# A change to a kernel

A Trainium2 kernel in raw Bass. Each change is traced through the code before it is run; then its result is given, and at the end why.

## The inputs

From the reference program:

~~~python
D_MODEL = 1024
BATCH = 1
SEQ = 256
DEPTH = 2
HEAD_DIM = 64
DIL_PAIRS = ((128, 1), (512, 4), (2048, 16))
N_DIL_GROUPS = len(DIL_PAIRS)
DIL_HEADS_PER_GROUP = 4
DIL_HEADS = N_DIL_GROUPS * DIL_HEADS_PER_GROUP
SB_HEADS = 4
DIL_WIDTH = DIL_HEADS * HEAD_DIM
SB_WIDTH = SB_HEADS * HEAD_DIM
DIL_OUT_WIDTH = DIL_HEADS_PER_GROUP * HEAD_DIM
N_BRANCHES = 2
IN_COLS = 3 * DIL_WIDTH + 3 * SB_WIDTH + N_BRANCHES * D_MODEL
D_FF = 2816
CONV_WIDTH = 3
ROPE_THETA = 500000.0
ROPE_DIM = HEAD_DIM // 4
Q_BLOCK = 128
NORM_EPS = 1e-5
MAX_POS_OFFSET = 4096
MASK_VALUE = -1e30
CHUNK = 64
N_MEM = 256
EPS = 1e-6
NEG_INF = -1e30
H_A = 8
DH_A = 64
D_LAT = 128
H_IDX = 8
DH_IDX = 64
TOPK_MAX = 256
H_B = 4
DH_B = 64
H_C = 16
H_C_KV = 2
G_C = H_C // H_C_KV
DH_C = 64
WINDOW = 128
WIN_CHUNKS = WINDOW // CHUNK
BAND = (WIN_CHUNKS + 1) * CHUNK
H_X = 4
DH_X = 64
D_FF_2 = 4 * D_MODEL
N_BUCKETS = 32
MAX_DIST = 1024
H_BIAS = H_A + H_B + H_C
N_EVEN = (DEPTH + 1) // 2
N_ODD = DEPTH // 2
def setup_inputs(seed=0):
    out = dict(first_inputs(seed))
    for name, value in second_inputs(seed + 1).items():
        if name != "x":
            out[name + "_2"] = value
    return out
def setup_inputs(seed=0):
    import zlib
    import numpy as np
    out = dict(_drawn_inputs(seed))
    spreads = {}
    factors = {'od_sinks_2': 8.0}
    for name, (base, spread) in spreads.items():
        noise = np.random.default_rng([zlib.crc32(name.encode()), seed]).standard_normal(out[name].shape)
        drawn = base * np.exp(spread * noise) if base else spread * noise
        out[name] = __import__('jax').numpy.asarray(drawn.astype(out[name].dtype))
    for name, factor in factors.items():
        out[name] = (out[name] * factor).astype(out[name].dtype)
    return out
~~~

## The kernel

This version passes the check below. Parts that the changes do not touch are left out, as marked.

~~~python
from contextlib import ExitStack
import concourse.bass as bass
import numpy as np
from concourse import mybir
F32 = mybir.dt.float32
F32R = mybir.dt.float32r
BF16 = mybir.dt.bfloat16
I32 = mybir.dt.int32
ALU = mybir.AluOpType
ACT = mybir.ActivationFunctionType
AX = mybir.AxisListType
P = 128
# ... lines 13 to 17 left out
HD = 64
# ... lines 19 to 48 left out
SCALE = HD ** -0.5
# ... lines 50 to 59 left out
C_ID, C_SBM, C_ADM, C_HOT, C_INV, C_ONE, C_TRI = 0, 128, 512, 768, 1280, 1288, 1416
# ... lines 61 to 165 left out
def build_network(nc, a, out):
    plan = Plan()
    at = 0
# ... lines 169 to 225 left out
    with ExitStack() as ctx:
# ... lines 227 to 242 left out
        work = sb("work", [P, 4608])
# ... lines 244 to 258 left out
        ps = ctx.enter_context(nc.psum_tensor("ps", [P, 8, 512], F32))
        band_dram = nc.dram_tensor("band", [NBIAS, BAND_SKEW * (PITCH + 1) + PITCH], F32, kind="Internal").ap()
        ident = cst[:, C_ID:C_ID + P]
# ... lines 262 to 269 left out
        cand = region[:, 7040:7296], work[:, 2560:2816]
        up_a, up_as, up_b = (work[:, 512 * i:512 * i + 512] for i in range(3))
        rstd_row = work[:, 1536:1536 + SEQ]
        low_part = work[:, 4096:4608]
        cv = work[:, 2048:2560]
        sl = work[:, 2560:3072]
        ut = work[:, 3072:3584]
        junk = work[:, 3072:4096]
        junk2 = qT[:, 0:8, :].rearrange("p b n -> p (b n)")
        junk_act = work[:, 0:2048].rearrange("p (i n) -> p i n", i=4)
        ystep = work[:, 2048:4096].rearrange("p (t n) -> p t n", t=TT)
        rt = work[:, 0:1536].rearrange("p (i t h d) -> p i t h d", i=4, t=TT, h=24)
        turned_in = o_nat[:].rearrange("p t (k n) -> p (t k) n", n=SEQ)
        sum_rows = work[:, 1024:1024 + 2 * P]
        band_rows = gain_b[0:NBIAS, 0:BAND_W]
        uk_nat = work[:, 0:512].rearrange("p (b n) -> p b n", b=4)
        ukT = work[:, 512:1024].rearrange("p (b n) -> p b n", b=4)
        uv = work[:, 1024:1536]
        kdup = work[:, 1536:2048]
# ... lines 289 to 355 left out
        at_x = sem("at_x")
        at_joint = sem("at_joint")
        at_ya = sem("at_ya")
        at_yd = sem("at_yd")
        at_o = sem("at_o")
# ... lines 361 to 438 left out
        def dilated_units():
            us = []
            for qt in range(TT):
                nk = P * (qt + 1)
                for h in range(HG):
                    parts, pv = [], []
                    for g in range(NG):
# ... lines 446 to 448 left out
                        pv += [proj[:, s, 1536 + i * HD:1536 + i * HD + HD] for s in range(qt + 1)]
# ... lines 450 to 474 left out
        def dsa_heads():
            hs = []
            for i in range(HA):
                b = half(i)
                hs.append((lambda qt, i=i, b=b: qT[b:b + 64, 8 + i // 2, qt * P:qt * P + P],
                           lambda nk, i=i, b=b: qT[b:b + 64, 12 + i // 2, 0:nk], causal, band_of(i),
                           lambda s, i=i: proj[:, s, HD * i:HD * i + HD], 2 * HB + i, out_beside(i), True))
            return hs
        def odd_heads():
            hs = []
            for i in range(HC):
                b, kv = half(i), i // 8
                hs.append((lambda qt, i=i, b=b: qT[b:b + 64, i // 2, qt * P:qt * P + P],
                           lambda nk, kv=kv, b=b: qT[b:b + 64, 8 + kv, 0:nk], causal, band_of(i),
                           lambda s, kv=kv: proj[:, s, 1152 + HD * kv:1152 + HD * kv + HD], i, out_columns(i), False))
            return hs
        def cross_heads():
            hs = []
            for i in range(HX):
                b = half(i)
                hs.append((lambda qt, i=i, b=b: qT[b:b + 64, i // 2, qt * P:qt * P + P],
                           lambda nk, i=i, b=b: qT[b:b + 64, 2 + i // 2, 0:nk], lambda qt: SEQ, lambda qt, nk: None,
                           lambda s, i=i: kvn[:, s, 256 + HD * i:256 + HD * i + HD], i, lambda qt, i=i: (6 + qt, P * (i // 2)), False))
            return hs
        stages = []
        for l in range(DEPTH):
            stages.append((("dil", l), dilated_units()))
        for l in range(DEPTH):
            if l % 2 == 0:
                heads = even_heads() + dsa_heads()
            else:
                heads = odd_heads()
            us = [head_unit(qt, *h) for j in range(0, len(heads), 2) for qt in range(TT) for h in heads[j:j + 2]]
            stages.append((("even" if l % 2 == 0 else "odd", l), us))
            stages.append((("cross", l), [head_unit(qt, *h) for qt in range(TT) for h in cross_heads()]))
        first_unit, n_units = {}, 0
        units_of = {}
        for k, us in stages:
            for d in us:
                d["wide"] = us[-1]["w"] > SEQ
                d["narrow"] = d["wide"] and d["w"] < 512
                d["deep"] = k[0] == "cross"
# ... lines 517 to 522 stand in the diff
            n_units += len(us)
        copied_by = []
        n_copies = {"dve": 0, "act": 0}
        for k, us in stages:
            for i, d in enumerate(us):
                if d["wide"]:
# ... lines 529 to 536 stand in the diff
        low_by_pool = sorted([2 * plan.jobs["w1", l, 1][0] + h for l in range(DEPTH) for h in range(2)] +
                             [2 * plan.jobs["wo", l][0] + 1 for l in range(DEPTH)] + [2 * plan.jobs["w1", l, 0][0] for l in range(DEPTH)])
        def wait_lo(eng, m):
            if m in low_by_pool:
                eng.wait_ge(lo_pool, low_by_pool.index(m) + 1)
            else:
                eng.wait_ge(lo_done, m + 1 - sum(k < m for k in low_by_pool))
        def wait_copied(eng, u):
            by, n = copied_by[u]
            eng.wait_ge(at_yd if by == "dve" else at_ya, n)
        x_after, total = {}, 0
        for key in [k for l in range(DEPTH) for k in (("mix", l), ("ffn", l))] + [("final", 0)] + \
                [k for l in range(DEPTH) for k in (("y2", l), ("yx", l), ("ym", l))]:
            total += 2 * TT if key[0] in ("yx", "final") else 3 if key[0] in ("y2", "ym") else 2
            x_after[key] = total
        def x_count(what, l=0):
            return x_after[what, l]
        by_columns = [k for l in range(DEPTH) for k in (("pa", l), ("down", l, NFB - 1))]
        by_columns += [("w2", l, NMB - 1) for l in range(DEPTH)]
        def wait_product(eng, key, tt, c=1):
            if c == 0 and key in by_columns:
                eng.wait_ge(cols_out, TT * by_columns.index(key) + tt + 1)
            else:
                eng.wait_ge(pe_out, 4 * plan.jobs[key][-1] + 3 + tt)
        def wait_cross_out(eng, l, tt, c):
            if tt == c == 1:
                eng.wait_ge(pe_out, 4 * plan.jobs["wo", l][0] + 4)
            else:
                eng.wait_ge(wo_out, 3 * l + 2 * tt + c + 1)
        def gate_bank(c, tt):
            return ((7, 6), (5, 4), (7, 5), (7, 7))[c][tt]
        def gates_taken(l, c, tt):
            return TT * (NGC * l + c) + tt + 1
        def heads_split(i, last):
            return {4: 15, 5: 15, 6: 15, 7: last}.get(i, 10 + i)
        def wait_turned(eng, n, f=1):
            eng.wait_ge(pe_out, 4 * n + 3 + f)
# ... lines 574 to 597 left out
        def sbk(h):
            return work[:, 3072 + 384 * h:3072 + 384 * (h + 1)]
        def sba(h):
            return work[:, 1536 + 384 * h:1536 + 384 * (h + 1)]
        def sbh(h):
            return mhi[:].rearrange("p b n -> p (b n)")[:, 384 * h:384 * (h + 1)]
        def sbl(h):
            return mlo[:].rearrange("p b n -> p (b n)")[:, 384 * h:384 * (h + 1)]
        def sbz(h):
            return work[:, 384 * h:384 * (h + 1)]
        def kdup2(tt, kv):
            return kdup[:, (2 * tt + kv) * P:(2 * tt + kv + 1) * P]
        def step_of(first, u, d):
            if d["pair"] is not None:
                at = 768 * (d["pair"] % 4) + d["at"]
                return work[:, at:at + d["w"]]
            at = first + (384 * (u % 4) if d["narrow"] else 768 * (u % 2) if d["wide"] else SEQ * (u % 4))
            return work[:, at:at + d["w"]]
        def slot_free(i):
            return 0 if i < 4 else 2 if i == 4 else i - 1
        def scores_of(u, d):
            if d["narrow"]:
                return ps[:, u % 4, 0:d["w"]]
            if d["wide"]:
                return ps[:, 2 * (u % 2):2 * (u % 2) + 2, :].rearrange("p b n -> p (b n)")[:, 0:d["w"]]
            if d["deep"]:
                return ps[:, d["bank"], 0:d["w"]]
            if d["pair"] is not None:
                wide_banks = (6, 2) if d["pair"] < 5 else (7, 3) if d["pair"] < 7 else (3, 6)
                return ps[:, (wide_banks if d["qt"] else (0, 1))[u % 2], 0:d["w"]]
            if d["columns"]:
                return ps[:, ((0, 1), (7, 3))[u // 2 % 2][u % 2], 0:d["w"]]
            return ps[:, u % 2, 0:d["w"]]
        def scores_pair(d):
            return ps[:, d["bank"]:d["bank"] + 2, 0:SEQ]
        def turned(u, d):
            if d["narrow"]:
                return scores_of(u, d)
            if d["wide"]:
                return ps[:, 4:6, :].rearrange("p b n -> p (b n)")[:, 0:d["w"]]
            if d["joint"]:
# ... lines 639 to 649 stand in the diff
                at = 3072 + (384 * (u % 4) if d["narrow"] else 768 * (u % 2))
                return work[:, at:at + d["w"]]
            at = 3072 + 512 * (u // 2 % 3)
            if d["joint"]:
                at = 3072 + 3 * P * d["pair"]
# ... lines 655 to 660 stand in the diff
            return work[:, at:at + d["w"]]
        def bank_of(key):
            if key[0] == "qk2" and key[2] in (2, 3):
                return 2
            if key[0] == "qkx" and key[2] == 2:
                return 5
            if key[0] == "ox":
                return 2 + key[2]
            if key[0] == "y1" and key[2] == "b":
                return 6
            if key[0] == "o2" and key[1] % 2 and key[2] < 2:
                return (2, 0)[key[2]]
            if key[0] == "o2" and key[1] % 2 == 0 and key[2] >= 2:
                return (6, 2)[key[2] - 2]
            if key[0] == "xm":
                return ((4, 5, 0, 1), (0, 1, 2, 3))[key[2]][key[3]]
            if key[0] == "xx":
                return (4, 5, 0, 1)[key[2]]
            return 4 + plan.groups[key] % 2
        def odd_heads_at(g):
            return o_nat[:, g // 2, 512 * (g % 2):512 * (g % 2) + 512]
        def odd_spread(g):
            at = (1024, 2560)[g % 2]
            return work[:, at:at + 512]
        def dsa_heads_at(g):
            return o_nat[:, g, 0:512]
        def dsa_spread_at(g):
            return work[:, 768 * g:768 * g + 512]
        def pair_free(s):
            return 0 if s < 4 else 8 if s == 4 else 4 * (s - 1)
        def dsa_slots(g):
            return slice(2 * HB + 4 * g, 2 * HB + 4 * g + 4)
        def index_banks(key):
            _, _, qt, g = key
            t = qt * (HA // 2) + g
            return bank_of(key), (6, 7, 6, 7, 6, 7, 7, 0)[t]
# ... lines 697 to 706 left out
        def group_ready(eng, key):
            eng.wait_ge(pe_grp, plan.groups[key] + 1)
        @block.sync
        def _(sp):
            x_src = a["x"][0].rearrange("(t p) d -> p t d", p=P)
            first, second = plan.chunks[0][2], plan.chunks[1][2]
            h = HALF
            sp.dma_start(raw[:, 0, 0:512], first[:, 0:512]).then_inc(first_block_in, 16)
            sp.dma_start(turned_in[:, 1:4, :], a["x_turned"][:, 1:4, :]).then_inc(x_mid_turned_in, 16)
            sp.dma_start(raw[:, 0, 512:h], first[:, 512:h]).then_inc(first_half_in, 16)
            sp.dma_start(raw[:, 0, h:CH], first[:, h:CH]).then_inc(landed[0], 16)
# ... lines 718 to 721 left out
            for n in range(2, NCH):
# ... lines 723 to 725 left out
                if n == RAW + 2:
# ... lines 727 to 729 left out
                    sp.dma_start(work[0:NBUCKET, 3840:3840 + NBIAS], a["rel_bias_table_2"]).then_inc(rows_in, 16)
                    sp.dma_start(ident, a["cst"][:, C_ID:C_ID + P]).then_inc(ident_in, 16)
# ... lines 732 to 748 left out
        def _(pool):
# ... lines 750 to 780 left out
            def spread_shares(l):
                pool.wait_ge(share_ready, l + 1)
                nc.gpsimd.tensor_copy(spread.rearrange("p (t h d) -> p t h d", t=TT, h=HG), rden[:, :, 0:HG].unsqueeze(3).to_broadcast([P, TT, HG, HD])
# ... lines 784 to 832 left out
            for l in range(DEPTH):
# ... lines 834 to 837 left out
                if l % 2 == 0:
# ... lines 839 to 843 left out
                    def spread_shares(g):
                        pool.wait_ge(dsa_weights, 2 * (l // 2) + g + 1)
                        pool.wait_ge(at_x, first_unit["even", l] + 4 * (5 + g))
                        nc.gpsimd.tensor_copy(dsa_spread_at(g).rearrange("p (t h d) -> p t h d", t=TT, h=HG),
                                              rden[:, :, dsa_slots(g)].unsqueeze(3).to_broadcast([P, TT, HG, HD])).then_inc(dsa_spread, 1)
# ... lines 849 to 856 left out
                else:
                    n_odd = HG * (l // 2)
                    def spread_weights(g):
# ... lines 860 to 862 left out
                        nc.gpsimd.tensor_copy(odd_spread(g).rearrange("p (t h d) -> p t h d", t=TT, h=HG),
                                              rden[:, :, HG * g:HG * g + HG].unsqueeze(3).to_broadcast([P, TT, HG, HD])).then_inc(shares_spread, 1)
                    spread_weights(0)
                    spread_weights(1)
                    for g in range(2):
                        blk = slice(2 * g, 2 * g + 2)
# ... lines 869 to 872 left out
                for k, key in enumerate(("y2", "yx", "ym")):
# ... lines 874 to 878 left out
                    if key == "yx":
# ... lines 880 to 882 left out
                        for tt in range(TT):
                            pool.wait_ge(cross_weights, TT * l + tt + 1)
                            nc.gpsimd.tensor_copy(cross_spread_at(tt).rearrange("p (h d) -> p h d", h=HX),
                                                  rden[:, tt, 0:HX].unsqueeze(2).to_broadcast([P, HX, HD])).then_inc(cross_spread, 1)
# ... lines 887 to 904 left out
        def _(pe):
            def half_chunk(n, h, hi, lo, k0, outs, first, final, stream=None, at=(0, 0), middle=None):
# ... lines 907 to 914 left out
                if 0 < m < HL:
                    for tt in range(TT):
                        for k in range(kh):
                            kx, rows_ = k0 + h * kh + k, slice(tt * P, tt * P + P)
                            for c0, w, bank in outs[tt]:
                                for a_part in (hi, lo):
                                    nc.tensor.matmul(ps[:, bank, 0:w], a_part[:, kx, rows_], wh[:, k, c0:c0 + w],
                                                     start=first and h == 0 and k == 0 and a_part is hi, stop=False)
                    wait_lo(pe, m)
                    for tt in range(TT):
                        for k in range(kh):
                            kx, rows_ = k0 + h * kh + k, slice(tt * P, tt * P + P)
                            for c0, w, bank in outs[tt]:
                                mm = nc.tensor.matmul(ps[:, bank, 0:w], hi[:, kx, rows_], wl[:, k, c0:c0 + w], start=False,
# ... lines 929 to 933 left out
                for tt in range(TT):
                    rows_ = slice(tt * P, tt * P + P)
                    for k in range(kh):
                        kx = k0 + h * kh + k
                        for c0, w, bank in outs[tt]:
                            o = ps[:, bank, at[tt]:at[tt] + w]
                            nc.tensor.matmul(o, hi[:, kx, rows_], wh[:, k, c0:c0 + w], start=first and h == 0 and k == 0 and (tt == 0 or at[1] == 0),
# ... lines 941 to 943 left out
                        for c0, w, bank in outs[tt]:
                            o = ps[:, bank, at[tt]:at[tt] + w]
                            nc.tensor.matmul(o, hi[:, kx, rows_], wl[:, k, c0:c0 + w], start=False, stop=False)
                        for c0, w, bank in outs[tt]:
                            o = ps[:, bank, at[tt]:at[tt] + w]
                            mm = nc.tensor.matmul(o, lo[:, kx, rows_], wh[:, k, c0:c0 + w], start=False,
# ... lines 950 to 955 left out
            def turned_half(n, h, bank0, stream=None):
# ... lines 957 to 965 left out
                for k0 in range(0, kh, step):
                    if stream and k0:
                        stream["need"](place(2 * h + 1))
                    for f in range(2):
                        both, top = ps[:, bank0 + f, :], ps[:, bank0 + f, 0:SEQ]
                        w = slice(f * P, f * P + P)
# ... lines 972 to 1006 left out
            def spread_row(key, l):
                pe.wait_ge(rstd_ready, rs_count[key, l])
                for tt in range(TT):
                    i = NORM[key, l]
                    mm = nc.tensor.transpose(ps[:, 0, tt * P:tt * P + P], rstd[:, i, tt:tt + 1].to_broadcast([P, P]), ident)
# ... lines 1012 to 1022 left out
            def column_chunk(n, hi, lo, k0, bank, first, inside=None, last=None):
                for c in range(2):
                    for h in range(2):
# ... lines 1026 to 1029 left out
                        for tt in range(TT):
                            xh, xl = (t[:, k0 + h, tt * P:tt * P + P] for t in (hi, lo))
                            o = ps[:, bank(tt, c), :]
                            nc.tensor.matmul(o, xh, wh, start=first and h == 0, stop=False)
# ... lines 1034 to 1061 left out
            def tall_job(key, hi, lo, k0, bank, first, final, between=None, stream=None, inside=None, last=None):
                ids = plan.jobs[key]
                for j, i in enumerate(ids):
# ... lines 1065 to 1067 left out
                    if key in by_columns and i == ids[-1]:
                        column_chunk(i, hi, lo, k0 + 2 * j, bank, first and j == 0, inside, last)
                        continue
                    outs = [[(0, 512, bank(tt, 0)), (512, 512, bank(tt, 1))] for tt in range(TT)]
                    for h in range(2):
                        half_chunk(i, h, hi, lo, k0 + 2 * j, outs, first and j == 0, final and j == len(ids) - 1, stream)
# ... lines 1074 to 1085 left out
            def turn_blocks(key, srcs):
                bank = group_bank(key)
                for j, src in enumerate(srcs):
                    mm = nc.tensor.transpose(bank[:, j * P:j * P + P], src, ident)
# ... lines 1090 to 1122 left out
                return dict(turn_to=turn_to, need=need, place=gs.index, ahead=ahead)
            def x_half(n):
                return lambda h: pe.wait_ge(x_ready, n - 1 + h)
            def x_quarters(n):
                return lambda g: pe.wait_ge(x_ready, n - 2 + min(g, 2))
            def attention_steps(key):
                us, u0 = units_of[key], first_unit[key]
                wide_units = us[-1]["w"] > SEQ
                def scores(i):
                    pair = [(u0 + i + j, us[i + j]) for j in range(2)]
                    if pair[0][1]["deep"]:
                        if i == 6:
                            pe.wait_ge(at_e, u0 + 2)
                    elif pair[0][1]["columns"]:
                        pe.wait_ge(at_t, u0 + max(i - 2, 0))
                    elif pair[0][1]["narrow"]:
                        if u0:
                            pe.wait_ge(at_t, u0)
                    elif u0 + i:
                        pe.wait_ge(at_t, u0 + i)
                        if wide_units and i == 4:
                            wait_copied(pe, u0 + 2)
                            wait_copied(pe, u0 + 3)
                    for (c0, n, q, k), (c1, _, q1, k1) in zip(pair[0][1]["parts"], pair[1][1]["parts"]):
                        m0 = nc.tensor.matmul(scores_of(*pair[0])[:, c0:c0 + n], q, k, start=True, stop=pair[0][1]["sel"] is None)
                        m1 = nc.tensor.matmul(scores_of(*pair[1])[:, c1:c1 + n], q1, k1, start=True, stop=pair[1][1]["sel"] is None)
                    if pair[0][1]["sel"] is not None:
                        m0, m1 = [nc.tensor.matmul(scores_of(u, d), ident_b[:], d["sel"], start=False, stop=True) for u, d in pair]
                    m0.then_inc(at_s, 1)
                    m1.then_inc(at_s, 1)
                def turn(i):
                    u, d = u0 + i, us[i]
                    pe.wait_ge(at_e, u + 1)
                    back = 4
                    if wide_units:
                        if not d["narrow"]:
# ... lines 1159 to 1164 stand in the diff
                    mm.then_inc(at_x, 1)
                def turn_joint(i):
                    u, d = u0 + i, us[i]
                    pe.wait_ge(at_joint, n_joint * (key[1] // 2) + i // 2 + 1)
                    if i >= 8:
                        wait_copied(pe, u - 8)
                    for b in range(d["w"] // P):
                        at = b * P
                        mm = nc.tensor.transpose(turned(u, d)[:, at:at + P], step_of(1536, u, d)[:, at:at + P], ident)
                    mm.then_inc(at_x, 2)
                def values(i):
                    u, d = u0 + i, us[i]
                    wait_copied(pe, u)
                    vw = d["pv"][0].shape[-1]
                    o = ps[:, d["o_bank"], d["o_col"]:d["o_col"] + vw]
                    for b, v in enumerate(d["pv"]):
                        mm = nc.tensor.matmul(o, values_of(u, d)[:, b * P:b * P + P], v, start=b == 0, stop=b == len(d["pv"]) - 1)
                    mm.then_inc(at_o, 2 if d["joint"] else 1)
                def column_values(i):
                    pair = [(u0 + i + j, us[i + j]) for j in range(2)]
                    for u, _ in pair:
                        wait_copied(pe, u)
                    n = len(us[i]["pv"])
                    for b in range(n):
                        for u, d in pair:
                            row = half(d["slot"])
                            mm = nc.tensor.matmul(ps[row:row + HD, d["o_bank"], d["o_col"]:d["o_col"] + P], d["pv"][b],
                                                  values_of(u, d)[:, b * P:(b + 1) * P], start=b == 0, stop=b == n - 1)
                    mm.then_inc(at_o, 2)
                def turn_pair(i):
                    if us[i]["joint"]:
                        turn_joint(i)
                    else:
                        turn(i)
                        turn(i + 1)
# ... lines 1200 to 1244 left out
            def turn_bias():
# ... lines 1246 to 1248 left out
                nc.tensor.matmul(bank[0:NBIAS, :], work[0:NBUCKET, 3840:3840 + NBIAS], cst[0:NBUCKET, C_HOT:C_HOT + BAND_W],
# ... lines 1250 to 1269 left out
            for l in range(DEPTH):
# ... lines 1271 to 1341 left out
                for h in range(0, HG, 2):
                    pe.wait_ge(sb_att, HG * l + h + 2)
                    def head_out(i, q0, q1):
                        return bank[i * HD:(i + 1) * HD, SEQ * (h // 2) + q0:SEQ * (h // 2) + q1]
                    def value(i, s):
                        return proj[:, s, 2816 + (h + i) * HD:2816 + (h + i + 1) * HD]
# ... lines 1348 to 1352 left out
                def turn_shares():
# ... lines 1354 to 1356 left out
                    for b in range(2):
                        for qt in range(TT):
                            mm = nc.tensor.transpose(bank[:, SEQ * b + P * qt:SEQ * b + P * qt + P], spread[:, SEQ * qt + P * b:SEQ * qt + P * b + P], ident)
# ... lines 1360 to 1413 left out
            for l in range(DEPTH):
# ... lines 1415 to 1493 left out
                if even:
# ... lines 1495 to 1499 left out
                    def scores(s):
                        fours = [(u0 + 4 * s + j, us[4 * s + j]) for j in range(4)]
                        for qt in range(TT):
                            pair = fours[2 * qt:2 * qt + 2]
                            pe.wait_ge(at_t, u0 + 4 * s - (0 if qt or not s else 2))
                            mms = []
                            for u, d in pair:
                                (_, _, q, k), = d["parts"]
                                mms.append(nc.tensor.matmul(scores_of(u, d), q, k, start=True, stop=d["sel"] is None))
                            if pair[0][1]["joint"]:
# ... lines 1510 to 1553 left out
                else:
                    n_odd = HG * (l // 2)
                    def turn_weights(g):
# ... lines 1557 to 1559 left out
                        if g == 1:
                            pe.wait_ge(at_t, first_unit["odd", l] + len(units_of["odd", l]) - 2)
# ... lines 1562 to 1571 left out
                    scores, turn, values = attention_steps(("odd", l))
                    n = len(units_of["odd", l])
# ... lines 1574 to 1609 left out
                def query(tt, gs):
                    n = plan.jobs["wq", l][0]
                    for g in gs:
# ... lines 1613 to 1619 left out
                        rows_ = slice(tt * P, tt * P + P)
                        for k in (2 * g, 2 * g + 1):
                            nc.tensor.matmul(o, mhi[:, k, rows_], wh[:, k % 4, :], start=k == 0, stop=False)
                            m0 = nc.tensor.matmul(o, mhi[:, k, rows_], wl[:, k % 4, :], start=False, stop=False)
                            m1 = nc.tensor.matmul(o, mlo[:, k, rows_], wh[:, k % 4, :], start=False, stop=k == KD - 1)
# ... lines 1625 to 1654 left out
                def first_up():
# ... lines 1656 to 1661 left out
                    def high(step, tt, g, fs=(0, 1)):
# ... lines 1663 to 1667 left out
                        rows_ = slice(tt * P, tt * P + P)
                        for f in fs:
                            both = ps[:, step_bank(step) + f, :].rearrange("p (i n) -> p i n", i=2)[:, :, rows_]
                            for k in (2 * g, 2 * g + 1):
                                nc.tensor.matmul(both, wh[:, k % 4, f * P:f * P + P], act2[:, k, :, rows_], start=k == 0 and tt == 0, stop=False)
# ... lines 1673 to 1750 left out
        def _(act):
# ... lines 1752 to 1757 left out
            def split_half(m_last):
                while n_split[0] <= min(m_last, 2 * NCH - 1):
# ... lines 1760 to 1763 left out
                    if m == 0:
                        act.wait_ge(first_half_in, 16)
                        nc.scalar.copy(whi[:, 0, 512:w], raw[:, 0, 512:w]).then_inc(hi_done, 1)
# ... lines 1767 to 1774 left out
                    nc.scalar.copy(whi[:, m % HL, 0:w], raw[:, n % RAW, h * w:h * w + w]).then_inc(hi_done, 1)
# ... lines 1776 to 1785 left out
            def stream_hi(tag, l, hi, row=None, gs=range(4), col=None):
                for g in gs:
# ... lines 1788 to 1791 left out
                        nc.scalar.activation(hi[:, 2 * g:2 * g + 2, :], two(bank), ACT.Copy, scale=col).then_inc(grp_act, 1)
                    elif row is None:
                        nc.scalar.copy(hi[:, 2 * g:2 * g + 2, :], two(bank)).then_inc(grp_act, 1)
                    else:
                        nc.scalar.activation(hi[:, 2 * g, :], bank[:, 0:SEQ], ACT.Copy, scale=gains[:, 2 * g, row:row + 1])
                        nc.scalar.activation(hi[:, 2 * g + 1, :], bank[:, SEQ:512], ACT.Copy,
                                             scale=gains[:, 2 * g + 1, row:row + 1]).then_inc(grp_act, 1)
            def loaded_hi(g, row, signal, first=None):
                ins = nc.scalar.activation(ahi[:, 2 * g, :], turned_in[:, 2 * g, :], ACT.Copy, scale=gains[:, 2 * g, row:row + 1])
                if first:
                    ins.then_inc(first, 1)
                    act.wait_ge(x_mid_turned_in, 16)
                nc.scalar.activation(ahi[:, 2 * g + 1, :], turned_in[:, 2 * g + 1, :], ACT.Copy,
                                     scale=gains[:, 2 * g + 1, row:row + 1]).then_inc(signal, 1)
            def take(key, dst, scale=1.0, cols=512, func=ACT.Copy):
                group_ready(act, key)
                bank = ps[:, bank_of(key), 0:cols]
                nc.scalar.activation(dst, bank, func, scale=scale).then_inc(grp_act, 1)
            def blocks(t, b0, n=2):
                return t[:, b0:b0 + n, :].rearrange("p b n -> p (b n)")
            def attention(key, each=None):
                us, u0 = units_of[key], first_unit[key]
                n, wide_units = len(us), us[-1]["wide"]
                def exponents(i):
                    u, d = u0 + i, us[i]
                    act.wait_ge(at_t, u + 1)
                    if wide_units:
                        if u0 + slot_free(i):
                            act.wait_ge(at_x, u0 + slot_free(i))
                    elif key[0] == "odd":
                        act.wait_ge(at_x, u - 3)
                    s = d["slot"]
                    nc.scalar.activation(step_of(1536, u, d), step_of(0, u, d), ACT.Exp, scale=-1.0,
                                         bias=low[:, d["qt"], s:s + 1], accum_out=den[:, d["qt"], s:s + 1]).then_inc(at_e, 1)
                if key[0] == "odd":
                    for i in range(0, n + 4, 4):
# ... lines 1828 to 1838 stand in the diff
                            exponents(i + 3)
                        each(i, False)
                    return
                if wide_units:
                    def copied(j):
                        act.wait_ge(at_x, u0 + j + 1)
                        if j >= 4:
                            act.wait_ge(at_o, u0 + j - j % 2)
                        nc.scalar.copy(values_of(u0 + j, us[j]), turned(u0 + j, us[j])).then_inc(at_ya, 1)
                    for i in range(n + WIDE_LAG):
                        each(i)
                        for j in range(4) if i == 0 else [i] if 4 <= i < n else []:
                            exponents(j)
                        for j in {3: (1, 3), 7: (5,)}.get(i, ()):
                            copied(j)
                    return
                def copied(s):
                    i = 4 * s if us[4 * s]["joint"] else 4 * s + 2
                    act.wait_ge(at_x, u0 + 4 * s + 4)
                    act.wait_ge(at_o, u0 + pair_free(s))
                    nc.scalar.copy(values_of(u0 + i, us[i], True), turned_pair(u0 + i, us[i])).then_inc(at_ya, 1)
                for s in range(n // 4 + 2):
                    if s < n // 4:
                        exponents(4 * s)
                        exponents(4 * s + 1)
                    if s >= 2:
                        copied(s - 2)
                    if s < n // 4:
                        exponents(4 * s + 2)
                        exponents(4 * s + 3)
                    each(s)
            def spread_row(key, l):
                act.wait_ge(row_out, row_at(key, l))
                nc.scalar.copy(rstd_row, ps[:, 0, 0:SEQ]).then_inc(row_ready, 1)
            def memory_hi(l, n0):
                split_half(n0 + 1)
# ... lines 1875 to 1894 left out
            for l in range(DEPTH):
# ... lines 1896 to 1910 left out
                for j in range(QKV1 // 512):
                    split_half(2 * plan.jobs["in1", l, j][-1] + 4)
                    scaled(("in1", l, j), ("x1", l), lambda tt: proj[:, tt, 512 * j:512 * j + 512], 512, [yb(0, j), yb(1, j)])
                    if l == 0 and j == 1:
                        take_bias()
                        act.wait_ge(ident_in, 16)
                        nc.scalar.copy(ident_b[:], ident).then_inc(ident_b_ready, 1)
# ... lines 1918 to 1930 left out
                for h in range(HG):
                    act.wait_ge(sb_keep, HG * l + h + 1)
                    nc.scalar.copy(sbh(h), sbk(h)).then_inc(sb_hi, 1)
# ... lines 1934 to 1946 left out
                nc.scalar.copy(blocks(mhi, 4), attended).then_inc(attended_hi, 1)
# ... lines 1948 to 1956 left out
                def low_a(b):
# ... lines 1958 to 1962 left out
                    nc.scalar.copy(two(low_part), halves_of(6)[1]).then_inc(a_low, 1)
                def low_b(b):
# ... lines 1965 to 1968 left out
                    nc.scalar.copy(two(low_part), halves_of(4)[1]).then_inc(b_low, 1)
                for b in range(NFB):
# ... lines 1971 to 1985 left out
                    nc.scalar.copy(blocks(mhi, 2 * (b % 4)), ut).then_inc(uhi, 1)
# ... lines 1987 to 2002 left out
            for l in range(DEPTH):
# ... lines 2004 to 2067 left out
                if even:
# ... lines 2069 to 2080 left out
                    def take_dsa(g):
                        act.wait_ge(diff_sum, TT * (l // 2) + g + 1)
                        act.wait_ge(at_o, first_unit["even", l] + 4 * HB + 8 * (g + 1))
                        nc.scalar.copy(dsa_heads_at(g), ps[:, (7, 3)[g], :]).then_inc(dsa_out, 1)
                    def dsa_high(g):
                        act.wait_ge(grp_dve, plan.by_number[plan.groups["o2", l, g]][2])
                        nc.scalar.copy(blocks(mhi, 2 * g), dsa_heads_at(g)).then_inc(dsa_hi, 1)
                    attention(("even", l), each=even_between)
                else:
                    n_odd = HG * (l // 2)
                    def sink_share(part):
                        heads = slice(8 * part, 8 * part + 8)
                        act.wait_ge(sink_arg, part + 1)
                        nc.scalar.activation(small[:, 12:14, heads], small[:, 14:16, heads], ACT.Exp).then_inc(sink_exp, 1)
                    def take_heads(g):
                        act.wait_ge(at_o, first_unit["odd", l] + 8 * (g + 1))
                        nc.scalar.copy(odd_heads_at(g), ps[:, (6, 2)[g % 2], :]).then_inc(heads_out, 1)
                    def heads_high(g):
                        act.wait_ge(grp_dve, plan.by_number[plan.groups["o2", l, g]][2])
                        nc.scalar.copy(blocks(mhi, 2 * g), odd_heads_at(g)).then_inc(heads_hi, 1)
# ... lines 2101 to 2124 left out
                    attention(("odd", l), each=odd_between)
# ... lines 2126 to 2167 left out
                for i, d in enumerate(us):
                    u = u0 + i
                    act.wait_ge(at_t, u + 1)
                    act.wait_ge(at_x, u - 3)
                    s = d["slot"]
                    nc.scalar.activation(step_of(1536, u, d), scores_of(u, d), ACT.Exp, scale=-1.0,
                                         bias=low[:, d["qt"], s:s + 1], accum_out=den[:, d["qt"], s:s + 1]).then_inc(at_e, 1)
                def copied(p):
                    u, d = u0 + 2 * p, us[2 * p]
                    act.wait_ge(at_x, u + 2)
                    act.wait_ge(at_o, u - 4)
                    nc.scalar.copy(values_of(u, d, True), turned_pair(u, d)).then_inc(at_ya, 1)
                def cross_hi(tt):
                    act.wait_ge(cross_scaled, TT * l + tt + 1)
                    nc.scalar.copy(cross_block(mhi, tt), by_block(cross_heads_at(tt))).then_inc(cross_high, 1)
# ... lines 2183 to 2213 left out
                for b in range(NMB):
# ... lines 2215 to 2219 left out
                    nc.scalar.copy(two(low_part), halves_of(step_bank(b))[1]).then_inc(m_low, 1)
# ... lines 2221 to 2225 left out
                    nc.scalar.copy(blocks(mhi, 2 * (b % 4)), ut).then_inc(m_hi, 1)
# ... lines 2227 to 2236 left out
        def _(dve):
# ... lines 2238 to 2273 left out
            def stream_lo(tag, l, hi, lo, row=None, gs=range(4), col=None):
                for g in gs:
# ... lines 2276 to 2278 left out
                    at = slice(2 * g, 2 * g + 2)
# ... lines 2280 to 2312 left out
            def attention(key, before=None, each=None):
                us, u0 = units_of[key], first_unit[key]
                n, wide_units = len(us), us[-1]["wide"]
                def joined(i):
# ... lines 2317 to 2322 left out
                    for j in (0, 2):
                        e0, e1 = (step_of(1536, u + j + k, us[i + j + k]) for k in range(2))
                        nc.vector.scalar_tensor_tensor(out=e0, in0=e1, scalar=rden[:, j // 2, s + 1:s + 2], in1=e0, op0=ALU.mult, op1=ALU.add).then_inc(at_joint, 1)
                def biased(i):
# ... lines 2327 to 2331 left out
                    elif key[0] == "odd":
                        dve.wait_ge(at_e, u - 3)
                    else:
                        dve.wait_ge(at_x, u0 + max(4 * (d["pair"] - 3), 0))
                    s = d["slot"]
                    nc.vector.tensor_tensor_reduce(out=step_of(0, u, d), in0=scores_of(u, d), in1=d["bias"], scale=1.0,
                                                   scalar=nsink[:, s:s + 1] if key[0] == "odd" else 3e38, op0=ALU.add, op1=ALU.min,
                                                   accum_out=low[:, d["qt"], s:s + 1]).then_inc(at_t, 1)
                if key[0] == "odd":
                    for i in range(0, n + 4, 4):
# ... lines 2342 to 2349 left out
                        for j in (i - 4, i - 2):
                            if j >= 0 and copied_by[u0 + j][0] == "dve":
                                dve.wait_ge(at_x, u0 + j + 2)
                                dve.wait_ge(at_o, u0 + j - 4)
                                nc.vector.tensor_copy(values_of(u0 + j, us[j], True), turned_pair(u0 + j, us[j])).then_inc(at_yd, 1)
                        each(i, False)
                    return
                if wide_units:
                    def copied(j):
                        dve.wait_ge(at_x, u0 + j + 1)
                        if j >= 4:
                            dve.wait_ge(at_o, u0 + j - j % 2)
                        nc.vector.tensor_copy(values_of(u0 + j, us[j]), turned(u0 + j, us[j])).then_inc(at_yd, 1)
# ... lines 2363 to 2370 left out
                def copied(s):
                    i = 4 * s
                    dve.wait_ge(at_x, u0 + i + 2)
                    dve.wait_ge(at_o, u0 + pair_free(s))
                    nc.vector.tensor_copy(values_of(u0 + i, us[i], True), turned_pair(u0 + i, us[i])).then_inc(at_yd, 1)
# ... lines 2376 to 2385 left out
            def norm_out(key, first, n, dst, ended, sums=True, outputs=True):
                us, u0 = units_of[key], first_unit[key]
                d = us[first]
                qt, s, bank, col = d["qt"], d["slot"], d["o_bank"], d["o_col"]
                r = rden[:, qt, s:s + n]
                dve.wait_ge(at_o, u0 + ended)
                if sums and key[0] == "odd":
# ... lines 2393 to 2396 left out
                if outputs:
                    nc.vector.tensor_tensor(dst, ps[:, bank, col:col + n * HD].rearrange("p (h d) -> p h d", d=HD),
                                            r.unsqueeze(2).to_broadcast([P, n, HD]), ALU.mult).then_inc(o_ready, 1)
            def heads_of(t, tt, c0, n, d=HD):
# ... lines 2401 to 2437 left out
            for l in range(DEPTH):
# ... lines 2439 to 2466 left out
                def gate_out(c, tiles=range(TT)):
                    at = slice(GC * c, GC * (c + 1))
# ... lines 2469 to 2477 left out
                for j in range(QKV1 // 512):
                    split_half(2 * plan.jobs["in1", l, j][-1] + 5)
                    if j == 2:
# ... lines 2481 to 2485 left out
                        qk = proj[:, :, 0:1536].rearrange("p t (h d) -> p t h d", d=HD)
# ... lines 2487 to 2554 left out
                dve.wait_ge(at_o, first_unit["dil", l] + len(units_of["dil", l]))
# ... lines 2556 to 2676 left out
            def finish_first_block(tiles):
                for tt in tiles:
                    for c in range(2):
                        cs = slice(512 * c, 512 * c + 512)
# ... lines 2681 to 2683 left out
            def add_normed(key, l, jobs, mid=None, banks=yb, before_second=None):
# ... lines 2685 to 2687 left out
                def gain(c, tt):
                    product(jobs[c], tt, c)
                    dve.wait_ge(ss_ready, n_sq[0] - 3 + 2 * c + tt)
                    cs = slice(512 * c, 512 * c + 512)
# ... lines 2692 to 2709 left out
                add(slice(0, 256))
                add(slice(256, 512))
                if mid:
                    mid()
                add(slice(512, D))
                dve.wait_ge(x_ready, x_count(key, l))
            def last_tiles(key, l, job):
# ... lines 2717 to 2720 left out
                def gain(tt, c):
                    product(job, tt, c)
                    dve.wait_ge(ss_ready, n_sq[0] - 3 + 2 * tt + c)
                    cs = slice(512 * c, 512 * c + 512)
# ... lines 2725 to 2738 left out
                add(0, slice(0, D)).then_inc(x_ready, 1)
# ... lines 2740 to 2744 left out
                for c in range(2):
                    add(1, slice(512 * c, 512 * c + 512)).then_inc(x_ready, 1)
                dve.wait_ge(x_ready, x_count(key, l))
            for l in range(DEPTH):
# ... lines 2749 to 2777 left out
                def latent_sums():
                    dve.wait_ge(ev_act, evs_act2(l, "in2", 2))
                    kd = kdup[:, 0:256].rearrange("p (t i d) -> p t i d", t=TT, i=2)
                    nc.vector.tensor_copy(kd, proj[:, :, 1152:1216].unsqueeze(2).to_broadcast([P, TT, 2, HD])).then_inc(kdup_ready, 1)
# ... lines 2782 to 2822 left out
                def odd_keys():
                    dve.wait_ge(ev_act, evs_act2(l, "in2", 2))
                    kd = kdup.rearrange("p (t k i d) -> p t k i d", t=TT, k=2, i=2)
                    for tt in range(TT):
                        ins = nc.vector.tensor_copy(kd[:, tt], proj[:, tt, 1024:1152].rearrange("p (k d) -> p k d", d=HD).unsqueeze(2)
                                                    .to_broadcast([P, 2, 2, HD]))
# ... lines 2829 to 2870 left out
                if even:
                    nlam = small[:, 7, 2:3]
                    n0 = 2 * plan.jobs["out2", l, 0][0]
                    def diff_out(qt):
                        dve.wait_ge(at_o, first_unit["even", l] + 4 * HB - 2 + 2 * qt)
# ... lines 2876 to 2916 left out
                else:
                    n_odd = HG * (l // 2)
                    def sink_args(part):
                        heads = slice(8 * part, 8 * part + 8)
                        dve.wait_ge(at_t, first_unit["odd", l] + 16 * (part + 1))
                        nc.vector.tensor_tensor(small[:, 14:16, heads], low[:, :, heads], nsink[:, heads].unsqueeze(1).to_broadcast([P, TT, 8]),
                                                ALU.subtract).then_inc(sink_arg, 1)
                    def weights(part):
                        heads = slice(8 * part, 8 * part + 8)
                        r = rden[:, :, heads]
                        dve.wait_ge(at_e, first_unit["odd", l] + 16 * (part + 1))
# ... lines 2928 to 2960 left out
                    attention(("odd", l), each=odd_between)
# ... lines 2962 to 2998 left out
                def copied(p):
                    u, d = u0 + 2 * p, us[2 * p]
                    dve.wait_ge(at_x, u + 2)
                    dve.wait_ge(at_o, u - 4)
                    nc.vector.tensor_copy(values_of(u, d, True), turned_pair(u, d)).then_inc(at_yd, 1)
# ... lines 3004 to 3010 left out
                def scale_heads(tt):
                    dve.wait_ge(grp_dve, plan.by_number[plan.groups["ox", l, tt]][2])
                    dve.wait_ge(at_o, u0 + HX * (tt + 1))
# ... lines 3014 to 3022 left out
                def gain(tt, c):
                    wait_cross_out(dve, l, tt, c)
                    dve.wait_ge(ss_ready, first_square + 2 * tt + c + 1)
                    cs = slice(512 * c, 512 * c + 512)
# ... lines 3027 to 3031 left out
                def add(tt, c):
                    cs = slice(512 * c, 512 * c + 512)
# ... lines 3034 to 3140 left out
~~~

## The check

Each version is built for the chip and then run in the instruction-level simulator with its race detector on. The run must end, and the outputs must be finite and agree with the reference within bounds. A version can fail by a data race, a semaphore race, a deadlock, NaN or inf, wrong values, a read of memory that it has not written, or a refusal by the build. The simulator fills memory that was never written with NaN and refuses most reads of bytes that still belong to an earlier tile.

## Change 1, to the kernel above

~~~diff
--- before.py
+++ after.py
@@ -517,6 +517,7 @@
                 d["joint"] = k[0] == "even" and d["slot"] < 2 * HB
                 d["pair"], d["at"] = (us.index(d) // 4, (0, P, 2 * P, 4 * P)[us.index(d) % 4]) if k[0] == "even" else (None, None)
                 d["columns"] = k[0] in ("odd", "cross")
+                d["halved"] = k[0] == "odd"
                 d["across"] = d["columns"] or k[0] == "even" and not d["joint"]
                 d["bank"] = (0, 2, 6, 0)[us.index(d) // 2] + us.index(d) % 2 if d["deep"] else None
             first_unit[k], units_of[k] = n_units, us
@@ -529,8 +530,10 @@
                     eng = ("dve", "act")[i % 2] if i < len(us) - 1 else "dve"
                 elif k[0] == "even":
                     eng = "act" if d["joint"] or d["qt"] else "dve"
+                elif d["deep"]:
+                    eng = ("dve", "dve", "dve", "act")[i // 2 % 4]
                 else:
-                    eng = (("dve", "dve", "dve", "act") if d["deep"] else ("act", "dve", "dve", "dve"))[i // 2 % 4]
+                    eng = ("act", "dve", "dve", "dve")[i // 4 % 4]
                 n_copies[eng] += d["wide"] or i % (4 if d["joint"] else 2) == 0
                 copied_by.append((eng, n_copies[eng]))
         n_joint = 2 * HB * TT // 2
@@ -639,11 +642,20 @@
                 return ps[:, 4 + d["pair"] % 2, P * d["qt"]:P * d["qt"] + d["w"]]
             at = d["w"] * (u % 2)
             return ps[:, 4 + u // 2 % 2, at:at + d["w"]]
+        def turned_at(u, d):
+            return P * (u // 2 % 2), d["w"] // 2
+        def turned_by_rows(u, d, b, f):
+            first, w = turned_at(u, d)
+            at = first + w * (u % 2) + HD * b
+            return ps[:, 4 + f, at:at + HD]
         def pair_width(d):
             return 3 * P if d["joint"] else 2 * d["w"]
         def turned_pair(u, d):
             if d["joint"]:
                 return ps[:, 4 + d["pair"] % 2, 0:pair_width(d)]
+            if d["halved"]:
+                first, w = turned_at(u, d)
+                return ps[:, 4:6, first:first + 2 * w].rearrange("p f (b j) -> p f b j", j=HD)
             return ps[:, 4 + u // 2 % 2, 0:pair_width(d)]
         def values_of(u, d, pair=False):
             if d["wide"]:
@@ -655,6 +667,8 @@
                 return work[:, at:at + pair_width(d)] if pair else work[:, at + P * d["qt"]:at + P * d["qt"] + d["w"]]
             if d["pair"] is not None:
                 at = 3072 + 768 * (d["pair"] % 2) + SEQ * d["qt"]
+            if pair and d["halved"]:
+                return work[:, at:at + pair_width(d)].rearrange("p (b f j) -> p f b j", f=2, j=HD)
             if pair:
                 return work[:, at:at + pair_width(d)]
             at += d["w"] * (u % 2)
@@ -1159,6 +1173,16 @@
                             wait_copied(pe, u - 1)
                     elif u >= back:
                         wait_copied(pe, u - back)
+                    if d["halved"]:
+                        if i % 4 == 0:
+                            wait_copied(pe, u - 2)
+                        for b in range(d["w"] // P):
+                            for f in range(2):
+                                rows_ = slice(HD * f, HD * f + HD)
+                                mm = nc.tensor.transpose(turned_by_rows(u, d, b, f), step_of(1536, u, d)[rows_, b * P:b * P + P], ident[rows_, rows_])
+                        if i % 4 == 3:
+                            mm.then_inc(at_x, 4)
+                        return
                     for b in range(d["w"] // P):
                         at = b * P
                         mm = nc.tensor.transpose(turned(u, d)[:, at:at + P], step_of(1536, u, d)[:, at:at + P], ident)
@@ -1828,11 +1852,11 @@
                         if i < n:
                             exponents(i)
                             exponents(i + 1)
-                        j = i - 4
-                        if j >= 0 and copied_by[u0 + j][0] == "act":
-                            act.wait_ge(at_x, u0 + j + 2)
-                            act.wait_ge(at_o, u0 + j - 4)
-                            nc.scalar.copy(values_of(u0 + j, us[j], True), turned_pair(u0 + j, us[j])).then_inc(at_ya, 1)
+                        for j in (i - 4, i - 2):
+                            if j >= 0 and copied_by[u0 + j][0] == "act":
+                                act.wait_ge(at_x, u0 + j + 2)
+                                act.wait_ge(at_o, u0 + j - 4)
+                                nc.scalar.copy(values_of(u0 + j, us[j], True), turned_pair(u0 + j, us[j])).then_inc(at_ya, 1)
                         each(i, True)
                         if i < n:
                             exponents(i + 2)
~~~

### Trace

1. The hunks, in order.
   - Units gain `d["halved"]`, true for `k[0] == "odd"` only.
   - `copied_by`: the cross choice is unchanged. Odd now picks the engine per four units (`i // 4 % 4`), touching `at_ya`/`at_yd` counts.
   - `turned_at`, `turned_by_rows` and `turned_pair` give a new layout across PSUM banks 4 and 5.
   - `values_of(pair=True)` for odd becomes a permuted view of `work`.
   - PE `turn`: an extra `wait_copied(pe, u - 2)`, 64-row transposes, and `at_x` raised by 4 once per four units.
   - ACT odd loop: copies for `j` in `(i - 4, i - 2)` instead of `i - 4` only.

2. Unit numbers. The `dil` stages hold TT·HG = 8 units each, 16 in all. Layer 0 even holds 16 heads × 2 = 32, and cross holds 8. So odd starts at u0 = 56, with 32 units. Since 56 % 4 = 0, `u % 2` and `u // 2 % 2` follow `i`. In a group of four, i%4 = 0, 1 have qt 0 (w = 128) and i%4 = 2, 3 have qt 1 (w = 256).

3. PSUM layout. For qt 0, `turned_at` gives (0, 64): unit 0 takes columns 0–63 and unit 1 takes 64–127, in both banks. For qt 1 it gives (128, 128): unit 2 takes 128–255 (b = 0, 1 at 128 and 192), and unit 3 takes 256–383. Nothing overlaps inside a group, and 384 columns fit in the bank's 512. Every group reuses the same columns.

4. Does the copied order match what `column_values` reads? Source `"p f (b j) -> p f b j"` for qt 1 is [128, 2, 4, 64]. The destination `"p (b f j) -> p f b j"` over 512 columns has the same shape. Unit 2 block b lands at 128b, with query half f at +64f. Unit 3 starts at 256, which is `at += d["w"] * (u % 2)`. For qt 0 the shapes are [128, 2, 2, 64], with unit 1 at 128. The reader's `values_of(u, d)[:, b * P:(b + 1) * P]` therefore sees keys on partitions and queries 0–127 in order, and every element read from PSUM was written in step 3. Values are right.

5. Transpose operands. Input `step_of(...)[rows_, ...]` is [64, 128] and `ident[rows_, rows_]` is a 64×64 identity block. The output is [128, 64] fp32 at partition 0. Both SBUF operands start at partition 0 or 64, so they share a row group. Scores in the passing code already use operands at partition 64 (`qT[b:b + 64, ...]`). All is fp32, so no dtype is narrowed.

6. Can the two row tiles collide? The Trainium skill's PSUM page says that different row tiles may not write one bank at the same time. Row half f always writes bank `4 + f`: rows 0–63 go to bank 4 and rows 64–127 to bank 5, for every b and unit. Bank and row tile never mix inside `turn`.

7. Does `at_x` still promise completion? Units 0–2 of a group increment nothing, and the last transpose of unit 3 adds 4. The TensorE page states that MATMULs start and complete in program order, so one increment on the last is sound. A copy waiting for `u0 + j + 2` is met only at `u0 + 4·(group + 1)`. The first pair's read of banks 4 and 5 thus cannot overlap PE writing the second pair.

8. Can the next group overwrite before the copies finish? At i = 4, u = 60: `wait_copied(pe, u - back)` covers unit 56 and `wait_copied(pe, u - 2)` covers unit 58, so both pairs of group 0 are out. At i = 28 these are units 80 and 82. At i = 0 they are 52 and 54, cross pairs already counted in the unchanged table. Both reads of each group are complete before its banks are reused.

9. Counts and engines. Groups 0 and 4 go to ACT, the other six to DVE: 4 pairs and 12 pairs. `n_copies[eng] += ... i % 2 == 0` counts one per pair. ACT at i = 4 copies pairs 0 and 2, and at i = 20 pairs 16 and 18. DVE's loop over `(i - 4, i - 2)` takes the rest, and its last trip, i = 32, takes 28 and 30. Order on each queue matches the counts. A group belongs to one engine, so ACT and DVE never read its banks together.

10. Does the coarser `at_x` stall ACT? `exponents(4)` waits for u - 3 = 57, now met at 60. That needs turns 0–3, which need `at_e` up to 60, and exponents 0–3 precede it. `exponents(6)` waits for 59, the same event. At i = 20, `exponents(20)` waits for 73, met at 76 by turns 16–19, and exponents 16–19 are earlier. DVE's `biased` waits for `at_e` at u - 3, an earlier exponent. No cycle appears among these.

11. Copies against values. Pair j writes slot `u // 2 % 3`, last used by pair j - 6. The wait `at_o >= u0 + j - 4` covers that pair's increment of 2. For ACT's new j = 18 this is u0 + 14, `column_values(12)`. `turn(20)` now needs copy 18, so PE must issue values 12 before turn 20. Also, `column_values` of a group's first pair must not stand before the turn of its second pair. The PE loop (lines 1574 to 1609) is left out. Values trailing the turns by one to three pairs, issued after the turn, satisfy both; the printed lines show no contrary order.

12. Stage edges. Cross `turn(0)` at u = 88 writes bank 4 and waits for copies 84 and 85, while pair 86's copy now reads bank 4 too. Odd `column_values(30)` waits for `wait_copied` of 86 and 87 earlier in the PE stream, so the read is finished. `o2` groups 2 and 3 may use bank 4 or 5. Their weights need part 1, whose `at_e` wait covers all 32 units, and their exact place is left out.

13. Forecast. No printed line shows a fault in layout, legality, counting or order. The riskiest new access is the copy spanning both banks 4 and 5; the single `at_x` increment of 4 and the added `wait_copied(pe, u - 2)` close it. What remains open is a deadlock if the unprinted PE loop interleaves values and turns differently. A pass is expected.

Verdict before the run: it passes the check (chance of passing: 80 in 100).

### Result

The version passed the check. It also gave the right result on a Trainium2 chip.

## Why change 1 passed

A near version failed with a data race:

~~~text
PsumBankConflict: PSUM bank conflict (core 0): Activation READ(ps) and the earlier DVE READ(ps) both use PSUM bank 4, partitions 0-31, and nothing orders them: the earlier instruction is DVE instruction #1202 and engine Activation is only synchronized with DVE instructions through #1197.
Prior Instruction I-14401 : DVE TensorCopy wait:S[at_o]>=54 out=[dt.float32@work_set+4096:[[4608, 128], [64, 2], [128, 4], [1, 64]]] in=[dt.float32@ps_set+2176:[[4096, 128], [512, 2], [1, 256]]]  update:S[at_yd]++1
[cut]
~~~

From that version to this one:

~~~diff
--- before.py
+++ after.py
@@ -531,6 +531,8 @@
                 elif k[0] == "even":
                     eng = "act" if d["joint"] or d["qt"] else "dve"
+                elif d["deep"]:
+                    eng = ("dve", "dve", "dve", "act")[i // 2 % 4]
                 else:
-                    eng = (("dve", "dve", "dve", "act") if d["deep"] else ("act", "dve", "dve", "dve"))[i // 2 % 4]
+                    eng = ("act", "dve", "dve", "dve")[i // 4 % 4]
                 n_copies[eng] += d["wide"] or i % (4 if d["joint"] else 2) == 0
                 copied_by.append((eng, n_copies[eng]))
@@ -1851,9 +1853,9 @@
                             exponents(i)
                             exponents(i + 1)
-                        j = i - 4
-                        if j >= 0 and copied_by[u0 + j][0] == "act":
-                            act.wait_ge(at_x, u0 + j + 2)
-                            act.wait_ge(at_o, u0 + j - 4)
-                            nc.scalar.copy(values_of(u0 + j, us[j], True), turned_pair(u0 + j, us[j])).then_inc(at_ya, 1)
+                        for j in (i - 4, i - 2):
+                            if j >= 0 and copied_by[u0 + j][0] == "act":
+                                act.wait_ge(at_x, u0 + j + 2)
+                                act.wait_ge(at_o, u0 + j - 4)
+                                nc.scalar.copy(values_of(u0 + j, us[j], True), turned_pair(u0 + j, us[j])).then_inc(at_ya, 1)
                         each(i, True)
                         if i < n:
~~~

With the new layout every odd group of four units lies across PSUM banks 4 and 5: `turned_pair` reads `ps[:, 4:6, first:first + 2 * w]`, qt 0 from column 0 and qt 1 from column 128. The two copies of one group therefore read the same two banks, and their `at_x` waits are met together, because `turn` raises `at_x` by 4 only at `i % 4 == 3`. The PSUM skill page states that two engines on one bank and quadrant collide, reads against reads included.

The line that keeps it right is `eng = ("act", "dve", "dve", "dve")[i // 4 % 4]`: one engine copies both pairs of a group, in queue order. Between groups, `wait_copied(pe, u - back)` and `wait_copied(pe, u - 2)` hold the transposes until both copies are out.

The near version chose by `i // 2 % 4`, so pairs 0, 8, 16 and 24 went to ACT while their group's other pair went to DVE. Its message shows that: a DVE copy from `ps_set+2176`, which is bank 4 column 128, waiting for `at_o` 54. That is u0 + j - 4 with u0 = 56 and j = 2. The Activation read of bank 4 is likely pair 0's copy. The loop over `(i - 4, i - 2)` lets ACT issue its second pair.

The trace in hindsight. The forecast was right. Step 9 decided it: "A group belongs to one engine, so ACT and DVE never read its banks together", with step 8 closing the boundary between groups. Recounted: u0 = 16 + 32 + 8 = 56; four ACT pairs (0, 2, 16, 18) and twelve DVE pairs; slot waits as given. Step 11 rested on left-out PE lines for the order of values and turns, and step 12 left the exact place of `o2` out; the pass settles the deadlock doubt of steps 11 and 13 and the stage edges for the check. Step 13 names the `at_x` increment and the added wait as what closes the risk, though the near version had both; the engine choice of step 9 is what it lacked.

To carry over. When a copy's source is re-laid so that two pairs share PSUM banks, check which engine copies each pair: two readers on different engines need an order between them even where their columns are disjoint.
